# A change to a kernel

A Trainium2 kernel in Tile. Each change is traced through the code before it is run; then its result is given, and at the end why.

## The inputs

From the reference program:

~~~python
D_MODEL = 1024
BATCH = 1
SEQ = 256
DEPTH = 4
GRID_W = 64
CTX_LEN = 256
N_MIXERS = 3
N_ATTN_LAYERS = (DEPTH + 2) // N_MIXERS
N_RWKV_LAYERS = (DEPTH + 1) // N_MIXERS
N_POOL_LAYERS = DEPTH // N_MIXERS
N_MOD = 6
EPS = 1e-6
N_HEADS = 16
N_KV_HEADS = 4
HEAD_DIM = D_MODEL // N_HEADS
GQA_REP = N_HEADS // N_KV_HEADS
Q_WIDTH = N_HEADS * HEAD_DIM
KV_WIDTH = N_KV_HEADS * HEAD_DIM
QKV_WIDTH = Q_WIDTH + 2 * KV_WIDTH
ROPE_THETA = 10000.0
Q_BLOCK = 128
RWKV_HEAD = 64
RWKV_HEADS = D_MODEL // RWKV_HEAD
DECAY_LORA = 64
ICLR_LORA = 64
GATE_LORA = 160
GN_EPS = RWKV_HEAD * 1e-5
N_DIRS = 2
POOL_WINDOWS = (2, 4, 8, 16)
POOL_GROUP = D_MODEL // len(POOL_WINDOWS)
D_FF = 4 * D_MODEL
kernel_name = "hybrid_attn_rwkv7_pool_dit"
~~~

The reference program's inputs, by name, type and shape:

~~~text
x: float32 [1, 256, 1024]
c: float32 [1, 1024]
ctx: float32 [1, 256, 1024]
c_ctx: float32 [1024]
w_mod: float32 [4, 1024, 6144]
b_mod: float32 [4, 6144]
norm1_g: float32 [4, 1024]
norm2_g: float32 [4, 1024]
mlp_w_in: float32 [4, 1024, 4096]
mlp_w_out: float32 [4, 4096, 1024]
attn_w_qkv: float32 [2, 1024, 1536]
attn_q_gain: float32 [2, 64]
attn_k_gain: float32 [2, 64]
attn_w_o: float32 [2, 1024, 1024]
rwkv_mu: float32 [1, 6, 1024]
rwkv_w_rkv: float32 [1, 3, 1024, 1024]
rwkv_w0: float32 [1, 2, 1024]
rwkv_w1: float32 [1, 2, 1024, 64]
rwkv_w2: float32 [1, 2, 64, 1024]
rwkv_a0: float32 [1, 2, 1024]
rwkv_a1: float32 [1, 2, 1024, 64]
rwkv_a2: float32 [1, 2, 64, 1024]
rwkv_g1: float32 [1, 1024, 160]
rwkv_g2: float32 [1, 160, 1024]
rwkv_k_k: float32 [1, 1024]
rwkv_k_a: float32 [1, 1024]
rwkv_r_k: float32 [1, 1024]
rwkv_ln_g: float32 [1, 1024]
rwkv_ln_b: float32 [1, 1024]
rwkv_w_o: float32 [1, 1024, 1024]
pool_w: float32 [1, 4, 256, 256]
pool_scale: float32 [1, 1024]
~~~

## The kernel

This version passes the check below. Parts that the changes do not touch are left out, as marked.

~~~python
import numpy as np
import concourse.bass as bass
import concourse.tile as tile
from concourse import mybir
from contextlib import ExitStack, contextmanager
F32 = mybir.dt.float32
F32R = mybir.dt.float32r
AF = mybir.ActivationFunctionType
ALU = mybir.AluOpType
PSUM = bass.MemoryType.PSUM
D = 1024
T = 256
# ... lines 13 to 16 left out
class Kern:
    def __init__(self, ctx, tc, d):
        self.ctx, self.tc, self.nc, self.d = ctx, tc, tc.nc, d
        nc = tc.nc
        P = lambda n, b, **k: ctx.enter_context(tc.tile_pool(name=n, bufs=b, **k))
# ... lines 22 to 44 left out
        cc = self.v["c"]
        e = self.const.tile([128, 8, 2], F32, name="sil")
        nc.scalar.activation(e, cc, AF.Exp, scale=-1.0)
# ... lines 48 to 51 left out
        nc.vector.tensor_mul(self.sc[:, :, 0:2], cc, e)
# ... lines 53 to 66 left out
    def ordered(self, on, steps):
        traced = self.nc.cur_bb.bb.instructions
        n = len(traced)
        steps()
        for i in list(traced[n:]) if on else ():
            if i.engine == mybir.EngineType.PE:
                if self.pe:
                    self.tc.add_manual_dep(i, self.pe.name, mybir.DependencyInfo(mybir.DependencyClass.NoSync,
                                           mybir.DependencyReason.DATA), reason="ordered")
                self.pe = i
    def pool(self, name, bufs=1, **k):
# ... lines 78 to 86 left out
    def tables_after(self, inst):
        with self.tc.issue_after(inst.ins):
            load = self.nc.scalar.preload_act_table_set(TABLES)
        with self.tc.issue_after(load.ins):
            yield
    @contextmanager
    def weights(self, name, nraw):
        with ExitStack() as st:
            P = lambda n, b, **k: st.enter_context(self.pool(name + n, b, **k))
            self.wraw, self.tmp = P("_raw", nraw), P("_tmp", 2)
            self.psa, self.psq = P("_psa", 2, space=PSUM), P("_psq", 1, space=PSUM)
            yield
    @contextmanager
    def products(self, name, n, split, pieces=1):
        self.split, self.pieces, self.ring = split, pieces, []
        with self.pool(name, n, space=PSUM) as self.psm, self.pool(name + "_sp", split) as self.wsp:
            yield
# ... lines 104 to 107 left out
    def fill(self, n):
        for _ in range(min(n, len(self.todo))):
            self.mods_step(*self.todo.pop(0))
    def sums(self, n):
        for _ in range(min(n, len(self.coming))):
# ... lines 113 to 125 left out
    def opening(self, c, A, p, out, rows):
# ... lines 127 to 129 left out
        yield
        p, t, out = p[:, c % 2], rows[:, c % 2], out[:, c]
# ... lines 132 to 141 left out
        yield
    def mods_step(self, i, g, k):
        nc = self.nc
        if (g, k) == (0, 0):
            m = self.modp.tile([128, 48, 2], F32, name="mod", tag="mod")
            self.mods[i] = dict(mod=m, B0=m[:, 0:8], G0=m[:, 16:24], B1=m[:, 24:32], G1=m[:, 40:48])
# ... lines 148 to 218 left out
    def mm3s(self, ws, xs, parts, nk=8):
        out = [self.psm.tile([128, NT], F32, name="mm", tag="mm")[:, :parts[-1][1]] for _ in ws]
# ... lines 221 to 264 left out
    def norm_tiles(self, pool, bufs=8):
        return [[pool.tile([128, NT], F32R, name="h" + z, tag="h" + z, bufs=bufs) for z in "HL"] for k in range(8)]
    def norm_split(self, A, B, lo, hi, pool, bufs=8):
# ... lines 268 to 272 left out
    def resid(self, ps, G, o, s, final=True):
        a, b = STREAMS[s]
        self.nc.vector.scalar_tensor_tensor(self.x[o][:, a:b], ps, G[:, o, s:s + 1], self.x[o][:, a:b],
# ... lines 276 to 278 left out
    def project(self, src, xs, G, lo, hi, final=True, nk=8, then=None):
        for o2 in range(4):
            raws = self.load(src(o2))
            tiles = [None, None]
            for parts in ([[p] for p in self.parts(lo, hi)] if final and o2 == 3 else [self.parts(lo, hi)]):
                p, q = parts[0][0], parts[-1][1]
                for j, raw in enumerate(raws):
                    if tiles[j] is None:
# ... lines 287 to 289 left out
                    for a, b in parts:
                        self.resid(ps[:, a:b], G, 2 * o2 + j, (a + lo) // T, final)
# ... lines 292 to 295 left out
    def mlp(self, i, lo, hi):
        nc, d = self.nc, self.d
        n = hi - lo
        with self.products(f"pm{i}", 4, 3), self.pool(f"mlp{i}") as pool:
# ... lines 300 to 331 left out
            assert not self.coming or self.coming[0][1:] == (0, 0)
    def pool_layer(self, i, j):
        nc, d = self.nc, self.d
        with self.products(f"pp{i}", 2, 2), self.pool(f"pool{i}") as pool, self.pool(f"pz{i}", 2, space=PSUM) as psz:
# ... lines 336 to 345 left out
            for g in range(4):
                if g % 2 == 0:
                    w = [z.rearrange("p (g k a) c -> p g k (a c)", g=2, k=2) for z in self.split_w(raw[:, g // 2])]
                outs = [self.psm.tile([128, NT], F32, name="mm", tag="mm") for _ in range(2)]
                for s, (a, b) in enumerate(STREAMS):
                    ps = psz.tile([128, 2, 256], F32, name="z", tag="z")
                    for tb in range(2):
                        n = 0
                        for kk in range(2):
                            hh, hl = [z[:, a + tb * 128:a + tb * 128 + 128] for z in h[2 * g + kk]]
                            wh, wl = [z[:, g % 2, kk] for z in w]
                            for x, y in ((hh, wh), (hl, wh), (hh, wl)):
# ... lines 358 to 368 left out
    def first_products(self, j, h):
# ... lines 370 to 372 left out
        self.mods[0] = dict(mod=m, B0=m[:, 0:8], G0=m[:, 16:24], B1=m[:, 24:32], G1=m[:, 40:48], A0=A)
# ... lines 374 to 377 left out
        parts = [self.split_tiles() for _ in range(4)]
        pv = [self.psm.tile([128, 2, 256], F32, name="mm", tag="mm") for _ in range(2)]
        pk = [self.psm.tile([128, NT], F32, name="mm", tag="mm") for _ in range(2)]
        def op_d(k):
            next(steps[k])
# ... lines 383 to 393 left out
        def op_k(k):
            hh, hl = h[k]
            for p, (wh, wl) in zip(pk, w[0]):
                for z, (x, y) in enumerate(((wh, hh), (wl, hh), (wh, hl))):
                    nc.tensor.matmul(p, lhsT=x[:, k], rhs=y, start=(k == z == 0), stop=(k == 7 and z == 2))
        def op_v(k):
            wh, wl = [x(k) for x in w[1]]
            for t in range(4):
                xh, xl = [x[:, t * 128:(t + 1) * 128] for x in h[k]]
                for z, (x, y) in enumerate(((xh, wh), (xl, wh), (xh, wl))):
                    nc.tensor.matmul(pv[t // 2][:, t % 2], lhsT=x, rhs=y, start=(k == z == t % 2 == 0), stop=(k == 7 and z == 2),
                                     skip_group_check=True)
        ops = dict(d=op_d, m=op_d, w=op_w, s=op_s, n=op_n, k=op_k, v=op_v)
# ... lines 407 to 412 left out
    def attn_layer(self, i, j, last):
        nc, d = self.nc, self.d
        nq = T if last else NT
        with ExitStack() as st:
# ... lines 417 to 486 left out
            if i:
# ... lines 488 to 495 left out
                for t in range(4):
                    ps = self.psm.tile([128, NT], F32, name="mm", tag="mm")
                    n = 0
                    for k in range(8):
                        hh, hl = [z[:, t * 128:(t + 1) * 128] for z in h[k]]
                        wh, wl = [w(k) for w in vw]
                        for a, b in ((hh, wh), (hl, wh), (hh, wl)):
# ... lines 503 to 549 left out
    def rwkv_layer(self, i):
        nc, d, v = self.nc, self.d, self.v
        with self.pool("rwR", side="right") as R:
# ... lines 553 to 555 left out
            G = self.need(i, 1)["G0"]
            with self.pool("rwW", side="right") as W, self.pool("ps_w", 1, space=PSUM, side="right") as psw:
                with self.pool("rwU") as U, self.pool("ps_u", 1, space=PSUM) as psu:
                    y = self.rwkv_scan(R, W, U, psw, psu, k, vv, r, hid, xr)
                self.scope.enter_context(self.weights("wb", 3))
                self.rwkv_output(R, W, psw, y, G)
    def rwkv_output(self, R, W, ps, y, G):
# ... lines 563 to 565 left out
        for o in range(8):
# ... lines 567 to 574 left out
            if o == 0:
                end = []
                for z, tag in enumerate(("key", "ta")):
                    t = W.tile([128, NT], F32, name=tag, tag=tag)
                    nc.sync.dma_start(t, d["w_ro_end"][:, z * NT:z * NT + NT])
                    H, L = [R.tile([128, NT], F32R, name="kvr", tag="kvr", bufs=24) for _ in range(2)]
# ... lines 581 to 585 left out
            for st, (a, b) in enumerate(STREAMS):
                self.resid(p[:, a:b], G, o, st, False)
        for st, (a, b) in enumerate(STREAMS):
            for o in range(8):
                p = bank()[:, a:b]
                self.mm3(p, end[o], lambda kk: [x[:, a:b] for x in y[7]], 1)
                self.resid(p, G, o, st)
            self.rstd(st)
    def rwkv_project(self, R, M, i):
# ... lines 595 to 604 left out
        hs = [M.tile([128, NT], F32, name="h", tag="h", bufs=8) for _ in range(8)]
# ... lines 606 to 624 left out
        def mix(mi, spare=False, dst=None):
            out = []
            first = not xx
            for k in range(8):
# ... lines 629 to 636 left out
                elif spare:
                    H, L = [R.tile([128, NT], F32R, name="kvr", tag="kvr", bufs=24) for _ in range(2)]
# ... lines 639 to 708 left out
        rest = [R.tile([128, NT], F32R, name="kvr", tag="kvr", bufs=24) for _ in range(6)]
# ... lines 710 to 712 left out
    def rwkv_scan(self, R, W, U, ps, psu, K, V, Rr, hid, xr):
# ... lines 714 to 730 left out
        rows = lambda g: slice(64 * g, 64 * g + 64)
        q4 = lambda ap: ap.rearrange("p (q t) -> p q t", q=4)
        g = lambda dd: 1 - dd
        units = [(dd, hh, q) for hh in range(2) for q in range(4) for dd in range(2)]
# ... lines 735 to 740 left out
        for z, (t, (_, l)) in enumerate(zip(shared, xr)):
            (nc.vector.tensor_copy, nc.scalar.copy)[z % 2](t, l)
        xr = [(h, t) for (h, _), t in zip(xr, shared + [l for _, l in xr[6:]])]
        queue = [(o, kk) for o in range(2, 8) for kk in range(8)]
        blocks = {}
        def block(o):
            raw = [W.tile([128, 4, 128], F32, name=n, tag=n, bufs=2) for n in ("yc", "yvar")]
            w = [U.tile([128, 8, 128], F32R, name=n, tag=n, bufs=2) for n in ("XR", "VU")]
# ... lines 749 to 754 left out
            blocks[o] = w, psu.tile([128, NT], F32, name="rps", tag=("chain", "yps")[o % 2], bufs=1)
        def later(n):
            for _ in range(min(n, len(queue))):
# ... lines 758 to 768 left out
        def warm(z):
            at = lambda plan: plan[min(self.it + 4, len(plan) - 1)].get(z, 0)
            for _ in range(at(WARM)):
                self.tc.keep_in_program_order(nc.tensor.matmul(wb[:, 0:T], lhsT=busy[:, 0:128], rhs=busy, start=True, stop=True))
            later(at(LATER))
        with self.pool("rwDram", 1, space=bass.MemoryType.DRAM) as dr:
# ... lines 775 to 791 left out
            def front_a(cc, s, w2, st):
                kc = K[cc]
                sl = slice(s * T, s * T + T)
                pk = pt(0)
                nc.tensor.matmul(pk[:, :T], lhsT=w2[32:64, 2], rhs=hid["kinv"][:, sl], start=True, stop=True)
                kkn = W.tile([128, T], F32, name="kkn")
                nc.vector.scalar_tensor_tensor(kkn, kc[:, sl], v["k_k"][:, cc:cc + 1], pk[:, :T], op0=ALU.mult, op1=ALU.mult)
                yield
# ... lines 800 to 802 left out
                self.in_turn([nc.tensor.matmul(pz[dd][:, z * T:z * T + T], lhsT=w2[rows(dd), z], rhs=hid[n][rows(dd), sl],
                                               start=True, stop=True) for z, n in enumerate("wa") for dd in range(2)])
                warm("a")
                for dd in range(2):
                    nc.scalar.activation(tw[:, dd], pz[dd][:, :T], AF.Tanh, bias=hb[:, dd, cc:cc + 1], scale=0.5)
                for dd in range(2):
                    nc.scalar.activation(ta[:, dd], pz[dd][:, T:], AF.Tanh, bias=hb[:, 2 + dd, cc:cc + 1], scale=0.5)
# ... lines 810 to 823 left out
                nc.scalar.activation(key, ta, AF.Identity, scale=ka[:, 0, cc:cc + 1], bias=ka[:, 1, cc:cc + 1])
# ... lines 825 to 829 left out
            def front_b(cc, s, st, it):
                E, iL = st["E"], st["iL"]
                AR = W.tile([128, 4, 2, 2, 64], F32, name="AR", tag="AR", bufs=3)
                KB = W.tile([128, 2, 4, 2, 64], F32, name="KB", tag="KB", bufs=2)
                for dd in range(2):
# ... lines 835 to 838 left out
                    nc.gpsimd.tensor_mul(AR[:, :, 1, g(dd)], tv(Rr[cc][:, s * T:s * T + T]), E[:, dd, :, 1:65])
                yield
                NG = U.tile([128, 2, 2, 4, 3, 64], F32, name="NG", tag="NG", bufs=2)
                for dd in range(2):
                    pg = [pt().rearrange("p (q z x) -> p q z x", q=4, z=2) for _ in range(2)]
                    self.in_turn([nc.tensor.matmul(flat(pg[hh][:, q]), lhsT=flat(KB[rows(hh), dd, q]),
                                                   rhs=AR[rows(hh), q, :, g(dd)], start=True, stop=True)
                                  for q in range(4) for hh in range(2)])
                    warm("b")
                    for hh in range(2):
                        nc.vector.tensor_mul(NG[:, dd, hh, :, 0:2], pg[hh], c["gmask"].rearrange("p (z x) -> p z x", z=2)
                                             .unsqueeze(1).broadcast_to([128, 4, 2, 64]))
                    nc.sync.dma_start(full(Ls[it % NB], g(dd)), NG[rows(g(dd)), dd, :, :, 0].rearrange("p h q x -> p (h q) x"))
                    yield
                st.update(AR=AR, KB=KB, NG=NG)
                base(st, it)
            def front_c(cc, s, st):
                vc, rc = V[cc], Rr[cc]
                lo = s * T
                sl = slice(lo, lo + T)
                AR, KB, NG, key = [st[n] for n in ("AR", "KB", "NG", "key")]
                XR = U.tile([128, 2, 4, 2, 64], F32, name="XR", tag="XR", bufs=2)
                VU = U.tile([128, 2, 4, 2, 64], F32, name="VU", tag="VU", bufs=2)
                for dd in range(2):
# ... lines 863 to 866 left out
                    nc.scalar.copy(NG[:, dd, :, :, 2], pn.rearrange("p q (h x) -> p h q x", h=2))
                    yield
# ... lines 869 to 873 left out
                yield
# ... lines 875 to 881 left out
                for dd in range(2):
                    for par in range(2):
                        nc.scalar.copy(VU[rows(dd), dd, par::2].rearrange("p q h x -> p q (h x)"), pv[rows(par), dd])
                st.update(XR=XR, VU=VU)
                yield
                ks = W.tile([128, T], F32, name="ks")
                nc.gpsimd.tensor_add(ks, key[:, 0], key[:, 1])
                nc.vector.scalar_tensor_tensor(ks, rc[:, sl], v["r_k"][:, cc:cc + 1], ks, op0=ALU.mult, op1=ALU.mult)
# ... lines 890 to 892 left out
            def base(st, it):
                L, X = Ls[it % NB], Xs[it % NB]
# ... lines 895 to 911 left out
                by_row = lambda ap: ap.unsqueeze(2).broadcast_to([64, 8, 8, 8])
                by_col = lambda ap: ap.rearrange("p a b -> p b a").unsqueeze(1).broadcast_to([64, 8, 8, 8])
                nc.vector.tensor_mul(tm, by_row(N16[:, 0:8, 8:16]), by_col(Z[:, 8:16, 8:16]))
                nc.vector.tensor_reduce(wt, tm, axis=mybir.AxisListType.X, op=ALU.add)
                nc.vector.tensor_mul(tm, by_row(Z[:, 0:8, 0:8]), by_col(wt))
                nc.vector.tensor_reduce(Z[:, 0:8, 8:16], tm, axis=mybir.AxisListType.X, op=ALU.add, negate=True)
                nc.vector.tensor_copy(Zt, Z.rearrange("p a b -> p b a"))
                XX = [U.tile([128, 2, 4, 64], F32, name="XT", tag="XT", bufs=2),
                      U.tile([128, 2, 4, 64], F32, name="X", tag="X", bufs=2)]
                for y in range(2):
                    nc.sync.dma_start(diag(X[y]), (Z, Zt)[y])
                for y in range(2):
                    for gg in range(2):
                        nc.sync.dma_start(XX[y][rows(gg)].rearrange("p h q t -> p (h q) t"), full(X[y], gg))
                st["XT"], st["X"] = XX
            def bank():
                return psu.tile([128, 2, 4, 64], F32, name="inv", tag="inv", bufs=2)
            def mv(st):
                NG, VU, XR = [st[n] for n in ("NG", "VU", "XR")]
                p = bank()
                for dd, hh, q in units:
                    nc.tensor.matmul(p[rows(g(dd)), hh, q], lhsT=NG[rows(dd), dd, hh, q, 0], rhs=VU[rows(dd), dd, q, hh],
                                     start=True, stop=True)
                warm("k")
                nc.scalar.copy(XR[:, :, :, 1], p)
                yield
            def levels(st):
                NG, XT, X = [st[n] for n in ("NG", "XT", "X")]
                L = lambda rw, dd, hh, q: NG[rw, dd, hh, q, 0]
                of = lambda t: (lambda rw, dd, hh, q: t[rw, hh, q])
                def prod(lhs, rhs):
                    p = bank()
                    for dd, hh, q in units:
                        u = (rows(g(dd)), dd, hh, q)
                        nc.tensor.matmul(p[u[0], hh, q], lhsT=lhs(*u), rhs=rhs(*u), start=True, stop=True)
                    return p
                for lv, m in enumerate((16, 32)):
                    def cols(t, z):
                        if m == 16:
                            return t.rearrange("p h q (k z m) -> p (h q) k z m", z=2, m=m)[:, :, :, z]
                        return t.rearrange("p h q (z m) -> p (h q) z m", z=2)[:, :, z]
                    Tz = Tm[lv]
                    p = prod(L, of(X))
                    warm("l")
                    if lv == 0:
                        nc.vector.tensor_mul(cols(Tz, 0), cols(p, 0), lmask.unsqueeze(1).broadcast_to([128, 8, 2, 16]))
                    else:
                        nc.scalar.mul(cols(Tz, 0), cols(p, 0), odd[:, 0:1])
                    yield
                    p = prod(of(Tz), of(XT))
                    if lv == 0:
                        p2 = prod(of(XT), of(Tz))
                    warm("m")
                    nc.vector.tensor_sub(cols(XT, 1), cols(XT, 1), cols(p, 1))
                    if lv == 0:
                        nc.vector.tensor_sub(cols(X, 0), cols(X, 0), cols(p2, 0))
                        yield
            def chunks(st):
                AR, NG, XR, VU, XT = [st[n] for n in ("AR", "NG", "XR", "VU", "XT")]
                G1 = U.tile([128, 2, 4, 64], F32, name="G1")
                for hh in range(2):
                    p = psu.tile([128, 4, 2, 64], F32, name="inv", tag="inv", bufs=2)
                    for q in range(4):
                        for dd in range(2):
                            nc.tensor.matmul(flat(p[rows(g(dd)), q]), lhsT=XT[rows(g(dd)), hh, q],
                                             rhs=flat(XR[rows(g(dd)), hh, q]), start=True, stop=True)
                    warm("h")
                    nc.scalar.copy(G1[:, hh], p[:, :, 0])
                    for dd in range(2):
                        nc.scalar.mul(VU[rows(g(dd)), dd, :, hh], p[rows(g(dd)), :, 1], -1.0)
                    yield
                P = U.tile([128, 2, 4, 64], F32, name="P", tag="P", bufs=2)
                Rp = U.tile([128, 2, 4, 64], F32, name="Rp", tag="Rp", bufs=2)
                pd = [psu.tile([128, 4, 2, 64], F32, name="inv", tag="inv", bufs=2) for _ in range(2)]
                self.in_turn([nc.tensor.matmul(flat(pd[dd][rows(hh), q]), lhsT=G1[rows(g(dd)), hh, q],
                                               rhs=flat(NG[rows(g(dd)), dd, hh, q, 1:3]), start=True, stop=True)
                              for hh in range(2) for q in range(4) for dd in range(2)])
                warm("i")
                for dd in range(2):
                    p = pd[dd]
# ... lines 992 to 997 stand in the diff
                    for q in range(4):
                        for hh in range(2):
# ... lines 1000 to 1014 stand in the diff
                P, Rp, Q, yp, lam = [st[n] for n in ("P", "Rp", "Q", "yp", "lam")]
                for q in range(4):
                    if s == 1 and q == 0:
                        S = U.tile([128, 2, 64], F32, name="S", tag="S", bufs=3)
                        nc.gpsimd.tensor_copy(S, Q[:, :, 0])
                        yield
                        yield
                        continue
                    So = S
                    if not (s == 0 and q == 3):
                        bank = psu.tile([128, NT], F32, name="chain", tag="chain", bufs=1)
                        p = bank[:, 0:128].rearrange("p (d t) -> p d t", d=2)
                        for dd in range(2):
                            for hh in range(2):
                                nc.tensor.matmul(p[rows(hh), dd], lhsT=P[rows(hh), dd, q], rhs=So[rows(hh), dd],
                                                 start=True, stop=True)
                        warm("x")
                        S = U.tile([128, 2, 64], F32, name="S", tag="S", bufs=3)
                        for dd in range(2):
                            nc.vector.scalar_tensor_tensor(S[:, dd], p[:, dd], lam[:, dd, q:q + 1], Q[:, dd, q],
                                                           op0=ALU.mult, op1=ALU.add)
                    yield
                    for dd in range(2):
                        for hh in range(2):
                            nc.tensor.matmul(yp[rows(hh), dd, q * 64:q * 64 + 64], lhsT=So[rows(hh), dd],
                                             rhs=Rp[rows(hh), dd, q], start=False, stop=True, skip_group_check=True)
                    if q < 3:
                        yield
            def finish_a(cc, s, yp, y2):
                sl = slice(s * T, s * T + T)
                y = self.sqr[:, 0:T]
                nc.scalar.copy(y, yp[:, 0])
                nc.vector.tensor_add(y, y, yp[:, 1, ::-1])
                yield
                yp = pt(0).rearrange("p (a t) -> p a t", a=2)
                nc.tensor.matmul(yp[:, 0], lhsT=c["center"], rhs=y, start=True, stop=True)
                nc.scalar.square(y, yp[:, 0])
                nc.scalar.copy(y2[0][:, sl], yp[:, 0])
                yield
                nc.tensor.matmul(yp[:, 1], lhsT=c["meanH"], rhs=y, start=True, stop=True)
                last[0] = nc.scalar.copy(y2[1][:, sl], yp[:, 1])
# ... lines 1056 to 1062 stand in the diff
                nc.vector.scalar_tensor_tensor(r, var, 1.5, r, op0=ALU.add, op1=ALU.mult)
# ... lines 1064 to 1069 stand in the diff
                nc.vector.tensor_mul(y, y, pf)
                H, L = [R.tile([128, NT], F32R, name="kvr", tag="kvr", bufs=24) for _ in range(2)]
                nc.scalar.copy(H, y)
                nc.vector.tensor_sub(L, y, H.bitcast(F32))
                out.append((H, L))
            out, ycs, last = [], [], [None]
            order = [(cc, s) for cc in range(8) for s in (1, 0)]
            S = None
            w2s = {}
            fl = lambda t: t.rearrange("p d q z t -> p (d q z t)")
            sts = {}
            def stage(op, n):
                cc, s = order[n]
                st = sts[n] = sts.get(n, {})
                if op == "a":
                    if s == 1:
                        w2s[cc] = [W.tile([128, 3, 128], F32, name="wl", tag="wl", bufs=2)]
                        nc.sync.dma_start(w2s[cc][0], d["w_l2"][cc][:, 0:3])
                    return front_a(cc, s, w2s[cc][0], st)
                if op == "b":
                    if n == 0:
                        clear()
                    return front_b(cc, s, st, n)
                if op == "c":
                    return front_c(cc, s, st)
                if op == "k":
                    return mv(st)
                if op == "l":
                    return levels(st)
                if op == "h":
                    if s == 1:
                        w2s[cc].append(W.tile([128, 2, 128], F32, name="wg", tag="wg", bufs=3))
                        nc.sync.dma_start(w2s[cc][1], d["w_l2"][cc][:, 3:5])
                    return chunks(st)
                if op == "x":
                    return chain(st, s)
                if op == "f":
                    if s == 1:
                        ycs.append([W.tile([128, NT], F32, name=n, tag=n, bufs=2) for n in ("yc", "yvar")])
# ... lines 1109 to 1139 stand in the diff
    "attn": [("rot", 128), ("cos", 256), ("sin", 256)],
    "pool": [("window", 2048)],
    "rwkvA": [("sel", 256)],
    "rwkvB": [("center", 128), ("gmask", 128), ("lmask", 32), ("odd32", 1), ("eye64", 64),
              ("scanm", 256)],
}
# ... lines 1146 to 1155 stand in the diff
LATER_SPLIT = 3
LEND = -2
EARLY, SINGLE = 7, 6
VECS = [("c", (8, 2)), ("b_mod", (4, 48)), ("norm_g", (4, 16)), ("pool_scale", (8,)), ("qk_gain", (2, 2)),
        ("mu", (6, 8)), ("w0", (2, 8)), ("a0", (2, 8)), ("k_k", (8,)), ("k_a", (8,)), ("r_k", (8,)), ("ln_g", (8,)),
        ("ln_b", (8,))]
HEADS = [4 * (2 * P + hf) + r for P in range(2) for r in range(4) for hf in range(2)]
def consts():
    f = np.float32
    c = {}
    eye = np.eye(128, dtype=f)
    c["ident"] = eye
    c["meanD"] = np.full((128, 128), 1.0 / D, f)
    t = np.arange(T)
    win = np.zeros((T, 4, T), f)
    for g, w in enumerate((2, 4, 8, 16)):
        lo, hi = np.clip(t - w // 2, 0, T), np.clip(t + w // 2, 0, T)
        inside = (t[:, None] >= lo) & (t[:, None] < hi)
        win[:, g] = inside * (f(1) / (hi - lo).astype(f)) - np.eye(T, dtype=f)
    c["window"] = win.reshape(2, 128, 4 * T).transpose(1, 0, 2).reshape(128, 8 * T)
    c["meanH"] = np.kron(np.eye(2, dtype=f), np.ones((64, 64), f)) / 64
    c["center"] = eye - c["meanH"]
    rot = np.zeros((128, 128), f)
    for p in range(128):
        if p % 64 < 32:
            rot[p + 32, p] = -1.0
        else:
            rot[p - 32, p] = 1.0
    c["rot"] = rot
    nf = 16
    inv = (f(10000.0) ** (-np.arange(nf, dtype=f) / f(nf))).astype(f)
    ar = (t // 64).astype(f)[:, None] * inv
    ac = (t % 64).astype(f)[:, None] * inv
    ang = np.concatenate([ar, ac], 1).astype(f).T
    ang = np.tile(ang, (4, 1)).astype(np.float64)
    c["cos"] = np.cos(ang).astype(f)
    c["sin"] = np.sin(ang).astype(f)
    sel = np.zeros((128, 8, 32), f)
    for o in range(8):
        for hf in range(2):
            sel[hf * 64:hf * 64 + 64, o, 2 * o + hf] = 1
    c["sel"] = sel.reshape(128, 256)
    a, b = np.meshgrid(np.arange(64), np.arange(64), indexing="ij")
    c["gmask"] = np.tile(np.concatenate([a < b, a <= b], 1).astype(f), (2, 1))
    k, z = a // 16, b[:, :32] // 16
    c["lmask"] = np.tile(k[:, :32] == 2 * z + 1, (2, 1)).astype(f)
    c["odd32"] = np.tile(a[:, :1] // 32, (2, 1)).astype(f)
    c["eye64"] = np.tile(np.eye(64, dtype=f), (2, 1))
    sm = np.ones((128, 4, 64), f)
    sm[:, :, 0] = 0
    c["scanm"] = sm.reshape(128, 256)
    return {"c_" + g: np.ascontiguousarray(np.concatenate([c[n] for n, _ in L], 1)) for g, L in CONSTS.items()}
def chan(a):
    a = np.asarray(a)
    a = a.reshape(a.shape[:-1] + (a.shape[-1] // 128, 128))
    return np.moveaxis(a, -1, 0)
def pieces(w):
    K, N = w.shape
    return np.ascontiguousarray(w.reshape(K // 128, 128, N // 256, 2, 128).transpose(2, 1, 3, 0, 4))
def layout(inp):
    inp = {k: np.asarray(v) for k, v in inp.items()}
    d = {}
    xx = np.concatenate([inp["x"][0], inp["ctx"][0]], 0)
    d["xT"] = np.ascontiguousarray(xx.T.reshape(8, 128, NT).transpose(1, 0, 2))
    d["w_mod"] = inp["w_mod"]
    wm = inp["w_mod"][0, :, :2048].reshape(8, 128, 2, 8, 128)
    d["w_mod0"] = np.ascontiguousarray(wm.transpose(3, 1, 0, 2, 4)).reshape(8, 128, 8, 256)
    d["w_in"] = np.stack([pieces(inp["mlp_w_in"][i]) for i in range(4)])
    wo = inp["mlp_w_out"]
    d["w_out"] = np.stack([np.concatenate([pieces(wo[i, f * 1024:(f + 1) * 1024]) for f in range(4)]) for i in range(4)])
    d["pool_w"] = np.ascontiguousarray(inp["pool_w"][0].reshape(2, 4, 128, 2, 128).transpose(2, 0, 1, 3, 4)).reshape(128, 2, 8, 128)
    hp = np.concatenate([np.arange(h * 64, h * 64 + 64) for h in HEADS])
    wq = inp["attn_w_qkv"]
    d["w_qk"] = np.stack([pieces(np.concatenate([w[:, hp], w[:, 1024:1280]], 1)) for w in wq])
    d["w_v"] = np.stack([np.ascontiguousarray(w[:, 1280:].reshape(8, 128, 256).transpose(1, 0, 2)) for w in wq])
    d["w_ao"] = np.stack([pieces(w[hp]) for w in inp["attn_w_o"]])
    v = {}
    qk = np.stack([inp["attn_q_gain"], inp["attn_k_gain"]], -1)
    v["qk_gain"] = np.tile(qk.transpose(1, 0, 2), (2, 1, 1))
    v["c"] = np.stack([chan(inp["c"][0]), chan(inp["c_ctx"])], -1)
# ... lines 1236 to 1248 left out
    l2 = np.stack([R("w2").reshape(128, D), R("a2").reshape(128, D), g2[:128],
# ... lines 1250 to 1256 left out
    d["vecs"] = np.ascontiguousarray(np.concatenate([v[n].reshape(128, -1) for n, _ in VECS], 1))
# ... lines 1258 to 1281 left out
def kernel(**inputs):
# ... lines 1283 to 1286 left out
    d = {n: nc.dram_tensor("in_" + n, a.shape, mybir.dt.from_np(a.dtype), kind="ExternalInput").ap()
         for n, a in arrays.items()}
# ... lines 1289 to 1291 left out
    r = run_bass_kernel_spmd(nc, [{"in_" + n: a for n, a in arrays.items()}], core_ids=[0])
    o = r.results[0]["out_x"]
    return np.ascontiguousarray(o.transpose(1, 0, 2).reshape(D, T).T)[None]
~~~

## The check

Each version is built for the chip and then run in the instruction-level simulator with its race detector on. The run must end, and the outputs must be finite and agree with the reference within bounds. A version can fail by a data race, a semaphore race, a deadlock, NaN or inf, wrong values, a read of memory that it has not written, or a refusal by the build. The simulator fills memory that was never written with NaN and refuses most reads of bytes that still belong to an earlier tile. Tile gives a tile its slot at its first write; tiles of one tag take their slots in the order in which the code first writes them, while other ready work may be reordered; a deadlock over slots is found when the kernel is built.

## Change 1, to the kernel above

~~~diff
--- before.py
+++ after.py
@@ -992,6 +992,15 @@
                     nc.vector.tensor_sub(P[:, dd], c["eye64"].unsqueeze(1).broadcast_to([128, 4, 64]), p[:, :, 1])
                     nc.vector.tensor_sub(Rp[:, dd], AR[:, :, 1, g(dd)], p[:, :, 0])
                 yield
+                yp = psu.tile([128, 2, T], F32, name="yps", tag="yps", bufs=1)
+                start = [True, True]
+                for dd in range(2):
+                    for q in range(4):
+                        for hh in range(2):
+                            nc.tensor.matmul(yp[rows(hh), dd, q * 64:q * 64 + 64], lhsT=VU[:, dd, q, hh],
+                                             rhs=NG[:, dd, hh, q, 1], start=start[hh], stop=True, skip_group_check=True)
+                            start[hh] = False
+                yield
                 p = psu.tile([128, 2, 4, 64], F32, name="inv", tag="inv", bufs=2)
                 Q = U.tile([128, 2, 4, 64], F32, name="Q", tag="Q", bufs=2)
                 for dd in range(2):
@@ -1000,15 +1009,6 @@
                             nc.tensor.matmul(p[rows(hh), dd, q], lhsT=NG[:, dd, hh, q, 2], rhs=VU[:, dd, q, hh],
                                              start=True, stop=True)
                 nc.vector.tensor_mul(Q, p, st["lam"].unsqueeze(3).broadcast_to([128, 2, 4, 64]))
-                yield
-                yp = psu.tile([128, 2, T], F32, name="yps", tag="yps", bufs=1)
-                start = [True, True]
-                for dd in range(2):
-                    for q in range(4):
-                        for hh in range(2):
-                            nc.tensor.matmul(yp[rows(hh), dd, q * 64:q * 64 + 64], lhsT=VU[:, dd, q, hh],
-                                             rhs=NG[:, dd, hh, q, 1], start=start[hh], stop=True, skip_group_check=True)
-                            start[hh] = False
                 st.update(P=P, Rp=Rp, Q=Q, yp=yp)
             def chain(st, s):
                 nonlocal S
@@ -1056,7 +1056,7 @@
             def inverse_std(var, r):
                 nc.scalar.activation(r, var, AF.Ln, bias=geps[:, 0:1])
                 nc.scalar.activation(r, r, AF.Exp, scale=-0.5)
-            def finish_b(cc, w2, y2, r):
+            def finish_b(cc, y2, r):
                 y, var = y2
                 nc.vector.scalar_tensor_tensor(var, var, GN, r, op0=ALU.add, op1=ALU.mult)
                 nc.vector.scalar_tensor_tensor(var, var, -0.5, r, op0=ALU.mult, op1=ALU.mult)
@@ -1064,6 +1064,7 @@
                 nc.vector.tensor_mul(y, y, r)
                 nc.scalar.activation(y, y, AF.Identity, scale=v["ln_g"][:, cc:cc + 1], bias=v["ln_b"][:, cc:cc + 1])
                 nc.gpsimd.tensor_add(y, y, V[cc])
+            def gate(cc, w2, y):
                 pf = pt(0)
                 nc.tensor.matmul(pf, lhsT=w2[:, 0], rhs=hid["g"][:, 0], start=True, stop=False)
                 nc.tensor.matmul(pf, lhsT=w2[0:32, 1], rhs=hid["g"][0:32, 1], start=False, stop=True)
@@ -1109,31 +1110,42 @@
                     return finish_a(cc, s, st["yp"], ycs[cc])
                 return norms(cc, s)
             def norms(cc, s):
+                two = []
                 if s == 0 and (cc % 2 or cc >= SINGLE):
                     two = list(zip((cc - 1, cc) if cc < SINGLE else (cc,), (self.ssum, self.sqr)))
                     with self.tables_after(last[0]):
                         for c2, r in two:
                             inverse_std(ycs[c2][1], r)
                     for c2, r in two:
-                        finish_b(c2, w2s[c2][1], ycs[c2], r)
+                        finish_b(c2, ycs[c2], r)
+                for c2, r in two:
+                    yield
+                    gate(c2, w2s[c2][1], ycs[c2][0])
                 yield
             self.pe = None
+            live = {}
             for n in range(-4, len(order)):
                 self.it = n
                 if n == LEND:
                     later(len(queue))
                     self.unpark()
-                live = {}
+                live = {"G": live["g"]} if "g" in live else {}
                 for op, ahead in STEPS[n >= 0]:
                     if not 0 <= n + ahead < len(order):
                         continue
                     if op == "w":
                         warm(ahead)
                         continue
+                    if op == "G":
+                        if op in live:
+                            self.ordered(n >= ORDERED, lambda: next(live[op], None))
+                        continue
                     if op not in live:
                         live[op] = stage(op, n + ahead)
                     self.ordered(n >= ORDERED, lambda: next(live[op], None))
-                assert all(next(z, live) is live for z in live.values())
+                assert all(next(z, live) is live for y, z in live.items() if y != "g")
+            for _ in live["g"]:
+                pass
             return out
 CONSTS = {
     "base": [("ident", 128), ("meanD", 128), ("meanH", 128)],
@@ -1146,10 +1158,10 @@
 OPENING = "d0 w0 d1 m0 m1 s0 n0 n1 w1 d2 m2 s1 d3 n2 k0 v0 m3 n3 k1 k2 d4 d5 v1 m4 k3 d6 d7 n4 v2 m5 m6 k4 n5 k5 n6 m7 w2 n7 v3 v4 k6 k7 v5 v6 v7"
 FIRST_HEADS = "k1 k0 p0 p1 q0 q1 v0"
 FILL = dict(mlp=[0, 0] + 24 * [1] + 6 * [0], attn=(1, 1, 2))
-AHEAD = dict(l=1, k=1, x=0, c=2, f=0, h=1, b=3, a=4, g=0)
+AHEAD = dict(l=1, k=1, x=0, c=2, f=0, h=1, b=3, a=4, g=0, G=-1)
 STEPS = [[(z, AHEAD[z]) for z in order.split()] for order in (
     "k l l l l c c c c c h h h h h h b b b b a a",
-    "l x l x x l k l x x x h h x x f c c c c c h h h f f b b b b a a g")]
+    "l G x l x x b l k l G G x x x h h x f c c c c c h f b h h a b b a g")]
 ORDERED = 0
 WARM = [dict(k=2, l=3, m=4, x=3)]
 LATER = [dict(a=2, b=2, c=2, d=2, k=4, l=4, m=4, h=4, i=4, x=4)] * 5 + [{}]
~~~

### Trace

1. The diff, in order.
   - `chunks`: the `yps` block (PSUM, bufs=1) moves ahead of the `inv`/`Q` block, with its yield.
   - `finish_b` loses `w2`. Its `pt(0)` part becomes `gate(cc, w2, y)`, which writes a `kvr` pair.
   - `norms`: `two` starts empty, and a yield stands before each `gate`.
   - Driver: `live` carries the old `g` generator as `G`, the assert skips `g`, and a drain follows the loop.
   - `AHEAD` gains `G=-1`, and the `STEPS` string for n >= 0 is rewritten.

2. `chunks`. Yields before: two in the `hh` loop, one after `Rp`, one after `Q`, so 4. After the change: two, one, then one after the `yp` matmuls, again 4. The new string has `h h`, `h`, `h h`, which is 5 tokens, so the body completes. `VU` halves are written by `nc.scalar.mul(VU[...], p[...], -1.0)` before the third yield, so both consumers follow them. In each row half, the first `yp` matmul has start=True and the later ones False. Rows 0:64 and 64:128 are different quadrants, and the Trainium skill's PSUM page states that the clear covers one bank times the written quadrants. The other half keeps its bits, so the moved block computes the same sums.

3. `G` arithmetic. At n=3, (cc, s)=(1, 0) gives `two` of length 2. The `g` token runs both `finish_b` calls and stops before the first gate. At n=4, `live = {"G": live["g"]}`. The first G runs gate 0, the second runs gate 1 and reaches the last yield, and the third ends the generator. At n=0, `0 <= n + ahead` is false for -1, so G is skipped. At n=15, cc=7 has one gate, and `for _ in live["g"]` drains it. The gate's name `y` is `ycs[c2][0]`, the tile `finish_b` wrote. `w2s[c2][1]` has tag `wg` with bufs=3 and is the tile loaded at stage `h`. The handoff is complete.

4. Does every other generator still complete before its consumer? The tokens of the new string are: l G x l x x b l k l G G x x x h h x f c c c c c h f b h h a b b a g. Counts: l 4, G 3, x 7, b 4, k 1, h 5, f 2, c 5, a 2, g 1. The old string had x 8 and f 3, with the others equal. `b`: 3 yields are printed in `front_b`, and 4 tokens finish it. `l`: 3 yields, 4 tokens. `k`: one yield, one token, and only an empty tail remains. Remaining: x and f.

5. `chain` by hand, s=0. q=0 yields twice (after S, and after the yp matmul under `if q < 3`), and q=1 and q=2 do the same. That makes 6. q=3 yields once, the seventh, and then writes `yp[rows(hh), dd, q * 64:...]` with start=False. For s=1, q=0 gives two bare yields, and the total is again 7. Seven tokens therefore leave the generator at the yield before the q=3 matmuls. They run only in `assert all(next(z, live) is live ...)`, where the generator ends and returns the default. The assert passes silently.

6. Who reads `yp` before that? The first `f` token, just after the seventh x, runs `nc.scalar.copy(y, yp[:, 0])` and `nc.vector.tensor_add(y, y, yp[:, 1, ::-1])`. It sees `yp` without the q=3 term in columns 192:256 of each direction. The late matmuls become writes after this read, so the contribution is lost for every chunk pair. The values are finite but wrong.

7. `finish_a` by hand. Token 1 runs copy and add, and stops at yield 1. Token 2 runs the center matmul, the square and the copy into `y2[0][:, sl]`, and stops at yield 2. The third part is `nc.tensor.matmul(yp[:, 1], lhsT=c["meanH"], ...)` and `last[0] = nc.scalar.copy(y2[1][:, sl], yp[:, 1])`. With two tokens it runs only in the assert, after token `g`.

8. Who reads `y2[1]`? `norms`, at `g` in the same iteration: `inverse_std(ycs[c2][1], r)`, whose first line is `nc.scalar.activation(r, var, AF.Ln, ...)` over all 512 columns.
   - n=0, s=1: nothing is read. The assert writes columns 256:512 of ycs[0][1].
   - n=1, (0, 0): `cc % 2` is 0 and 0 < SINGLE, so `two` is empty. The assert writes columns 0:256.
   - n=2, (1, 1): a new `yvar` tile, columns 256:512 written in the assert.
   - n=3, (1, 0): `two` covers cc=0 and cc=1. ycs[0][1] is complete, but ycs[1][1] has only columns 256:512. Columns 0:256 are written by the late copy, traced after this Ln.

9. Could those bytes be valid anyway? Tag `yvar` in W has 2 buffers, and `block(o)` uses the same tag for raw weight tiles of [128, 4, 128], 512 floats wide. These come from `later(len(queue))` at n=-2 or earlier. The new tile owns the slot from its first write at n=2, and no line of that tile fills columns 0:256 before the Ln. The Ln has no producer to wait on there and meets bytes of the earlier tile.

10. Could slots block first? The fourth h token writes a new `yps` tile (bufs=1) while the late q=3 matmuls still target the old one. Those matmuls are traced outside `self.ordered`, so no edge of its chain places them behind the ordered PE instructions. Their inputs (`So`, `Rp`) and the reads before them are complete. The late `meanH` matmul reads `self.sqr` after `norms` has overwritten it with `r`, but `norms` before its gates needs no later PE work. No cycle follows from printed lines. The allocator inside `pt` is left out, so its slots cannot be checked.

11. Work moved into `gate`: matmuls from SBUF into PSUM, a VectorE multiply with one PSUM input, a ScalarE copy, a VectorE subtract. All are legal. The `kvr` pair is taken in the same order as before, one iteration later.

12. Weighing. Two faults are certain on every schedule: the lost q=3 term (finite, visible only at the output comparison) and the Ln over half of `yvar` before its write, at n=3. The second is met first, as a refused read of bytes that the tile has not written. A slot deadlock at build is a lesser possibility. The forecast is a read of stale or unwritten memory.

Verdict before the run: it reads memory that it has not written, or goes out of bounds (chance of passing: 3 in 100).

### Result

The version read memory that it had not written, or went out of bounds.

~~~text
RuntimeError: Attempt to read data for sbuf tensor yvar_8303 (id: 1072) accessed memory that's potentially conflicting with
  - yvar_6716 (line 747, 
~~~

## Trying a fix

Steps 7 to 9 found this: yvar_8303 is the half-filled norm tile, and yvar_6716 from line 747 (`block`) likely the slot's earlier owner; the message is cut there. The `STEPS` string must supply a third `f` before `g`, and an eighth `x` before `f` for steps 5 and 6.

~~~diff
--- before.py
+++ after.py
@@ -1162,5 +1162,5 @@
 STEPS = [[(z, AHEAD[z]) for z in order.split()] for order in (
     "k l l l l c c c c c h h h h h h b b b b a a",
-    "l G x l x x b l k l G G x x x h h x f c c c c c h f b h h a b b a g")]
+    "l G x l x x b l k l G G x x x h h x x f c c c c c h f f b h h a b b a g")]
 ORDERED = 0
 WARM = [dict(k=2, l=3, m=4, x=3)]
~~~

Eight `x` tokens run the q=3 matmuls before `yp` is read, and three `f` tokens fill `y2[1]` before the Ln. Adjacent `f f` leaves no new `pt` tile between the center and `meanH` matmuls. The second `b` still writes `NG` (bufs=2) ahead of the last two `h` tokens, so that write waits for their matmuls; the failing version evidently built with that order. A later fault hidden by the refused read is the remaining risk, and a pass is likely. Chance of passing: 88 in 100.

The patched version passed the check.

The pass confirms the patch: it cures the fault by restoring both token counts, and it keeps the rest of the change. The patched version was not run on a chip. It gives up only other work between `finish_a`'s `center` and `meanH` parts, which the old string also lacked. The added `x` and `f` were not run apart. A third `f` placed later, before `g`, would also fill the tile in trace order, but that was not run, and whether it builds rests on the allocator inside `pt`, whose lines are left out.

## Why change 1 failed

A tile's bytes must be written before they are read; the check and the code give this rule. A generator with n yields, other than `g`, runs to its end in n + 1 tokens; with n tokens its last part runs in the `assert` after `g`. Before the change, three `f` and eight `x` tokens protected these lines.

A chip would be harmed too: the Ln would take bytes left by the slot's earlier tile, and `finish_a` would read `yp` without its q=3 term.

The trace in hindsight. The forecast was right. Steps 7 and 8 decided it, and step 9's account of the shared tag fits the message. Step 4's "with the others equal" overlooks `G`, which has three tokens in the new string and none in the old one; nothing in the forecast rests on it. The result settles step 10's open doubt about slots: the run reached a data read, so the build found no deadlock, and the patched version built too. The lost q=3 term of steps 5 and 6, and step 10's late `meanH` read of `self.sqr` after `r` is put there, follow from the code, but the first run stopped before its outputs were compared, so it shows neither. The patched version removes both, and its outputs agree with the reference. Step 10 left the allocator inside `pt` unchecked because its lines are left out.

To carry over. When a change rewrites a string that steps generators, count each generator's yields plus one against its tokens. Where a token is short, find which instructions slip into the final drain, who reads their results earlier, and who overwrites their inputs earlier.
